# A change to a kernel

A Trainium2 kernel in raw Bass. Each change is traced through the code before it is run; then its result is given, and at the end why.

## The inputs

From the reference program:

~~~python
D_MODEL = 1024
BATCH = 1
SEQ = 256
DEPTH = 1
DEC_BATCH = 8
DEC_SEQ = 1
PAST_LEN = 2048
PAGE_SIZE = 128
GLA_HEADS = 4
GLA_DK_T = D_MODEL // 2
GLA_DV_T = D_MODEL
GLA_DK = GLA_DK_T // GLA_HEADS
GLA_DV = GLA_DV_T // GLA_HEADS
GK_RANK = 16
GATE_NORMALIZER = 16.0
GLA_CHUNK = 64
D_GMLP = D_MODEL
MIX_HEADS = 4
MIX_DH = D_GMLP // MIX_HEADS
MIX_CHUNK = 128
N_EXPERTS = 32
TOP_K = 4
D_FF = D_MODEL
SWIGLU_LIMIT = 7.0
SWIGLU_ALPHA = 1.702
MOE_BLOCK = 128
D_PLE = 256
EPS = 1e-6
SPLIT_SIZES = (GLA_DK_T, GLA_DK_T, GLA_DV_T, GLA_DV_T, GK_RANK, D_GMLP, D_GMLP, D_MODEL, D_MODEL)
N_IN = 2 * GLA_DK_T + 2 * GLA_DV_T + GK_RANK + 2 * D_GMLP + 2 * D_MODEL
kernel_name = 'gla_gmlp_moe_hybrid_step'
_drawn_inputs = setup_inputs
def setup_inputs(seed: int = 0) -> dict:
    key = jax.random.key(seed)
    ks = jax.random.split(key, 32)
    def nrm(k, shape, scale):
        return jax.random.normal(k, shape, jnp.float32) * scale
    return {
        'x_prompt': nrm(ks[0], (BATCH, SEQ, D_MODEL), 1.0),
        'x_sample': nrm(ks[1], (DEC_BATCH, DEC_SEQ, D_MODEL), 1.0),
        'state_gla': nrm(ks[2], (DEPTH, DEC_BATCH, GLA_HEADS, GLA_DK, GLA_DV), 0.5),
        'p_prompt': nrm(ks[3], (DEPTH, BATCH, SEQ, D_PLE), 1.0),
        'p_sample': nrm(ks[4], (DEPTH, DEC_BATCH, DEC_SEQ, D_PLE), 1.0),
        'norm1_g': 1.0 + nrm(ks[5], (DEPTH, D_MODEL), 0.05),
        'w_in': nrm(ks[6], (DEPTH, D_MODEL, N_IN), D_MODEL ** -0.5),
        'w_gk2': nrm(ks[7], (DEPTH, GK_RANK, GLA_DK_T), GK_RANK ** -0.5),
        'b_gk': nrm(ks[8], (DEPTH, GLA_DK_T), 0.1),
        'gla_norm_g': 1.0 + nrm(ks[9], (DEPTH, GLA_DV), 0.05),
        'v_norm_g': 1.0 + nrm(ks[10], (DEPTH, D_GMLP), 0.05),
        'v_norm_b': nrm(ks[11], (DEPTH, D_GMLP), 0.02),
        'w_sp': nrm(ks[12], (DEPTH, MIX_HEADS, MIX_CHUNK, MIX_CHUNK), MIX_CHUNK ** -0.5),
        'b_sp': 1.0 + nrm(ks[13], (DEPTH, MIX_HEADS, MIX_CHUNK), 0.1),
        'w_o': nrm(ks[14], (DEPTH, D_MODEL, D_MODEL), D_MODEL ** -0.5),
        'norm2_g': 1.0 + nrm(ks[15], (DEPTH, D_MODEL), 0.05),
        'w_router': nrm(ks[16], (DEPTH, D_MODEL, N_EXPERTS), D_MODEL ** -0.5),
        'b_router': nrm(ks[17], (DEPTH, N_EXPERTS), 0.01),
        'w_gate': nrm(ks[18], (DEPTH, N_EXPERTS, D_MODEL, D_FF), D_MODEL ** -0.5),
        'b_gate': nrm(ks[19], (DEPTH, N_EXPERTS, D_FF), 0.01),
        'w_up': nrm(ks[20], (DEPTH, N_EXPERTS, D_MODEL, D_FF), D_MODEL ** -0.5),
        'b_up': nrm(ks[21], (DEPTH, N_EXPERTS, D_FF), 0.01),
        'w_down': nrm(ks[22], (DEPTH, N_EXPERTS, D_FF, D_MODEL), D_FF ** -0.5),
        'b_down': nrm(ks[23], (DEPTH, N_EXPERTS, D_MODEL), 0.01),
        'norm3_g': 1.0 + nrm(ks[24], (DEPTH, D_MODEL), 0.05),
        'w_ple_gate': nrm(ks[25], (DEPTH, D_MODEL, D_MODEL), D_MODEL ** -0.5),
        'w_ple_proj': nrm(ks[26], (DEPTH, D_PLE, D_MODEL), D_PLE ** -0.5),
        'final_g': 1.0 + nrm(ks[27], (D_MODEL,), 0.05),
    }
def setup_inputs(seed=0):
    import zlib
    import numpy as np
    out = dict(_drawn_inputs(seed))
    spreads = {}
    factors = {'b_gate': 8.0, 'b_up': 8.0, 'b_down': 8.0, 'norm3_g': 7.173}
    for name, (base, spread) in spreads.items():
        noise = np.random.default_rng([zlib.crc32(name.encode()), seed]).standard_normal(out[name].shape)
        drawn = base * np.exp(spread * noise) if base else spread * noise
        out[name] = __import__('jax').numpy.asarray(drawn.astype(out[name].dtype))
    for name, factor in factors.items():
        out[name] = (out[name] * factor).astype(out[name].dtype)
    return out
~~~

## The kernel

This version passes the check below. Parts that the changes do not touch are left out, as marked.

~~~python
from contextlib import ExitStack
import numpy as np
import concourse.bass as bass
from concourse import mybir
F32 = mybir.dt.float32
I32 = mybir.dt.int32
U32 = mybir.dt.uint32
ALU = mybir.AluOpType
ACT = mybir.ActivationFunctionType
AX = mybir.AxisListType
P = 128
EPS = 1e-6
# ... lines 13 to 19 stand in the diff
FRONT_SLOTS = 6
# ... lines 21 to 26 stand in the diff
                y_prompt, y_sample, st_prompt, st_sample, mix_v_sample):
    L, D = x_prompt.shape[1:]
    NS = x_sample.shape[0]
    T = L + NS
    NB = L // P
    KT = D // P
    H, DK, DV = state_gla.shape[2:]
    RANK = w_gk2.shape[1]
    E = w_gate.shape[1]
    MH = w_sp.shape[1]
    DP = p_prompt.shape[3]
    PK = DP // P
    NCH = L // GLA_CHUNK
    HALF = KT // 2
    MAX_OV = T * TOP_K // CAP + 1
    LEVELS = (T - 1) // CAP
    ROUNDS = E // UNROLL
    BLOCKS = [(b, P, b * P) for b in range(NB)] + [(NB, NS, L)]
# ... lines 45 to 53 left out
    NFRONT = len(ztiles) // 2
# ... lines 55 to 80 left out
    with ctx:
        def sb(name, shape, dt=F32):
            return ctx.enter_context(nc.sbuf_tensor(name, shape, dt))
        def sem(name):
            return ctx.enter_context(nc.semaphore(name))
        bank = [ctx.enter_context(nc.psum_tensor(f"bank{i}", [P, 512], F32)) for i in range(8)]
        def view(tensor, at, *shape):
            n = int(np.prod(shape))
            v = tensor[:, at:at + n]
            if len(shape) == 1:
                return v
            names = "abcd"[:len(shape)]
            return v.rearrange("p (%s) -> p %s" % (" ".join(names), " ".join(names)),
                               **dict(zip(names[1:], shape[1:])))
        ring = sb("ring", [P, SLOTS * SLOT])
# ... lines 96 to 106 stand in the diff
        small = sb("small", [P, 128])
        ov_table = sb("ov_table", [P, 2 * MAX_OV + 1])
        ov_table_i = sb("ov_table_i", [P, 2 * MAX_OV + 1], I32)
# ... lines 110 to 114 left out
        regB = sb("regB", [P, (NB + 1) * D])
        regC = sb("regC", [P, (NB + 1) * D])
        regD = sb("regD", [P, KT * T])
        regE = sb("regE", [P, max(2 * D + H * T, (KT + 2) * T + MAX_OV * E)])
        w00 = sb("w00", [NS, MH])
        dw = sb("dw", [NS, MH * NS])
        rk = sb("rk", [P, NB + 1])
        hTv = view(hT, 0, KT, T)
# ... lines 123 to 129 stand in the diff
        def front_buffer(*shape, late=False):
            at = place[late]
# ... lines 132 to 142 left out
        kT = front_buffer(H, T)
# ... lines 144 to 150 left out
        WT = front_buffer(MH, P, late=True)
        st = front_buffer(2, H * DV, late=True)
# ... lines 153 to 159 stand in the diff
        wgk, wgk2, gkT = view(regD, 0, KT, RANK), view(regD, P, H * DK), view(regD, P + H * DK, T)
        vrows, wsp = view(regD, 1024, P), view(regD, 1024 + P, MH, P)
        p_tok = view(sb("p_tok", [P, (NB + 1) * DP]), 0, NB + 1, DP)
        vngrow, vnbrow, bspT = view(regE, 0, D), view(regE, D, D), view(regE, 2 * D, H, T)
# ... lines 164 to 171 stand in the diff
        def small_tile(n):
# ... lines 173 to 201 left out
        ld_x, ld_vec, ld_gk, ld_bias, ld_p = sem("ld_x"), sem("ld_vec"), sem("ld_gk"), sem("ld_bias"), sem("ld_p")
        ld_wsp, ld_rows, ld_router = sem("ld_wsp"), sem("ld_rows"), sem("ld_router")
        slot_loaded = [sem(f"slot_loaded{s}") for s in range(SLOTS)]
# ... lines 205 to 209 left out
        z_done, misc_done, chunk_used = sem("z_done"), sem("misc_done"), sem("chunk_used")
# ... lines 211 to 218 left out
        o_squares, o_sum, o_root, o_ready = sem("o_squares"), sem("o_sum"), sem("o_root"), sem("o_ready")
# ... lines 220 to 224 left out
        h_ready, hg_ready, hrow_done, router_done = sem("h_ready"), sem("hg_ready"), sem("hrow_done"), sem("router_done")
        h_squares, h_sum, h_root = sem("h_squares"), sem("h_sum"), sem("h_root")
# ... lines 227 to 232 stand in the diff
            sem(n) for n in ("gate_done", "gate_free", "gate_pre", "gate_act", "h3_ready"))
        ysq_ready, y_stat, y_sum, y_root, yrow_done = (
# ... lines 235 to 253 stand in the diff
        main, extra = Pass("main"), Pass("extra")
        main.used, extra.used = chunk_used, sem("extra_used")
        extra_loaded = [sem(f"extra_loaded{s}") for s in range(PER_EXPERT)]
# ... lines 257 to 262 left out
        def zbank(tile):
# ... lines 264 to 270 stand in the diff
        K3 = [(w_gate, "gate"), (w_up, "up"), (w_down, "down")]
        def chunk_source(e, c):
            w = K3[c // 4][0]
            return w[0, e, (c % 4) * 2 * P:(c % 4 + 1) * 2 * P, :].rearrange("(k p) f -> p k f", p=P)
        def chained(eng, s, base=0):
            n = [0]
            def link(ins):
                ins.then_inc(s, 1)
                n[0] += 1
                eng.wait_ge(s, base + n[0])
# ... lines 281 to 284 left out
        def _(sp):
            for b, rows, t0 in BLOCKS:
                src = x_prompt[0, t0:t0 + rows, :] if b < NB else x_sample[:, 0, :]
                sp.dma_start(x_tok[0:rows, b, :], src).then_inc(ld_x, 16)
            for n in range(NFRONT):
                kind, f = ztiles[2 * n]
                if n >= FRONT_SLOTS:
                    sp.wait_ge(z_done, 2 * (n - FRONT_SLOTS + 1))
                w = w_o[0] if kind == "wo" else w_in[0]
# ... lines 294 to 309 stand in the diff
                    sp.wait_ge(st_stored[1], 16 * NS // 2)
                load(m)
            TURN = UNROLL * PER_EXPERT
            with sp.Fori(0, ROUNDS - 1) as i:
                for r in range(SLOTS, SLOTS + TURN):
                    sp.wait_ge(chunk_used, i * TURN + (r - SLOTS + 1))
                    sp.dma_start(by_k[r % SLOTS], chunk_source(i * UNROLL + r // PER_EXPERT, r % PER_EXPERT))\
                        .then_inc(slot_loaded[r % SLOTS], 16)
# ... lines 318 to 339 stand in the diff
                dst = y_prompt[0, t0:t0 + rows, :] if b < NB else y_sample[:, 0, :]
                sp.dma_start(dst, x2[0:rows, b, :]).then_inc(y_stored, 16)
            sp.wait_ge(y_stored, 16 * len(BLOCKS))
        @block.gpsimd
        def _(pool):
            link = chained(pool, pool_step)
            pool.memset(ident[:, :], 0.0)
            pool.memset(before[:, :], 1.0)
            pool.memset(upto[:, :], 1.0)
            pool.memset(ones[:, :], 1.0)
            pool.memset(scanmask, 1.0)
            link(pool.memset(vrows, 0.0))
            pool.affine_select(out=ident[:, :], in_=ident[:, :], compare_op=ALU.not_equal, fill=1.0, base=0,
                               pattern=[[-1, P]], channel_multiplier=1)
            pool.affine_select(out=before[:, :], in_=before[:, :], compare_op=ALU.is_gt, fill=0.0, base=0,
                               pattern=[[1, P]], channel_multiplier=-1)
            pool.affine_select(out=upto[:, :], in_=upto[:, :], compare_op=ALU.is_ge, fill=0.0, base=0,
# ... lines 357 to 365 stand in the diff
            for b in range(2):
# ... lines 367 to 370 left out
            pool.tensor_copy(bspT[:, :, L:T], bspT[:, :, 0:1].to_broadcast([P, H, NS])).then_inc(bsp_ready, 1)
# ... lines 372 to 390 left out
            pool.wait_ge(z_done, zcount(("ga", KT - 1)))
            pool.memset(view(regA, 0, KT * T), 0.0)
            pool.wait_ge(misc_done, mcount(("oT", KT - 1)))
            pool.memset(x2[:, NB, :], 0.0)
# ... lines 395 to 401 stand in the diff
            pool.wait_ge(st_stored[1], 16 * NS // 2)
        @block.tensor
        def _(pe):
            mm = nc.tensor.matmul
            turn = nc.tensor.transpose
# ... lines 407 to 423 left out
            def misc_step(x):
# ... lines 425 to 434 left out
                elif kind in ("nT", "xT"):
                    src = xn if kind == "nT" else x_tok
# ... lines 437 to 440 left out
                elif kind == "gk":
                    pe.wait_ge(ld_gk, 32)
                    pe.wait_ge(misc_free["vector"], mby[:mcount(("nT", KT - 1))].count("vector"))
# ... lines 444 to 453 stand in the diff
                        ins = turn(out[:, t0:t0 + rows], p_tok[0:rows, b, f * P:(f + 1) * P], ident[0:rows, 0:rows])
                elif kind == "wsp":
# ... lines 456 to 461 left out
                elif kind in ("vT", "vgT"):
                    tile = ("v" if kind == "vT" else "vg", f)
                    pe.wait_ge(*freed(zby, z_free, zpos[tile]))
                    src = t[f % 2 + (2 if kind == "vgT" else 0)]
                    for b, rows, t0 in BLOCKS:
                        ins = turn(out[0:rows, b * P:(b + 1) * P], src[:, t0:t0 + rows], ident[:, :])
                elif kind == "kdT":
                    pe.wait_ge(gla_in_ready, 1)
                    b, rows, t0 = BLOCKS[f]
# ... lines 471 to 527 left out
                elif kind == "oT":
                    pe.wait_ge(o_ready, 2)
# ... lines 530 to 532 left out
            for x in plan:
                if x[0] == "z":
# ... lines 535 to 543 stand in the diff
                        f = i * HALF + j
                        ins = turn(bank[2 + 2 * b + i][0:rows, j * P:(j + 1) * P], hTv[:, f, t0:t0 + rows], ident[:, :])
# ... lines 546 to 558 left out
            for c in range(NB + 1):
# ... lines 560 to 622 stand in the diff
            with pe.If(n_extra > 0):
# ... lines 624 to 650 stand in the diff
                ins = mm(bank[4][:, 0:T], ones[:, :], sqT[:, k, :], start=(k == 0), stop=(k == KT - 1))
            ins.then_inc(rms_done, 1)
            for f in range(KT):
                s = (LAST + f // 2) % SLOTS
                if f % 2 == 0:
                    pe.wait_ge(slot_loaded[s], expert_loads(LAST + f // 2))
# ... lines 657 to 679 left out
        def _(dve):
# ... lines 681 to 701 left out
            for f in range(KT):
                dve.wait_ge(misc_done, mcount(("nT", f)))
                v.tensor_scalar(nT[:, f, :], mbank(("nT", f))[:, 0:T], vec(f), None, ALU.mult)\
# ... lines 705 to 711 stand in the diff
                            upto[:, :].unsqueeze(1).to_broadcast([P, MH, P]), ALU.mult).then_inc(empty("wsp"), 1)
# ... lines 713 to 932 left out
            def select(ps, item, col, w_col, offset=None):
                if offset is None:
                    at_rank = lambda b: rankv[:, b, col]
                else:
                    vlink(v.tensor_scalar(rk[:, :], rankv[:, :, col].rearrange("p b e -> p (b e)"), offset, None,
# ... lines 938 to 980 stand in the diff
            select(main, 0, bass.ds(0, 1), bass.ds(0, 1))
            for b, rows, _ in BLOCKS:
                for i in range(2):
                    c = slice(i * 512, (i + 1) * 512)
                    if b == 0 and i == 0:
                        dve.wait_ge(zeros_ready, 1)
# ... lines 987 to 998 left out
            link(v.scalar_tensor_tensor(ov_table[:, MAX_OV:2 * MAX_OV], iota_c[:, 0:MAX_OV], 1.0,
                                        ov_table[:, MAX_OV:2 * MAX_OV], ALU.add, ALU.subtract))
            link(v.tensor_scalar(ov_table[:, MAX_OV:2 * MAX_OV], ov_table[:, MAX_OV:2 * MAX_OV], float(CAP), None,
# ... lines 1002 to 1017 stand in the diff
            with dve.If(n_extra > 0):
                with dve.Fori(0, n_extra) as i:
# ... lines 1020 to 1028 stand in the diff
            link = chained(dve, tail_step)
            dve.wait_ge(main.added, (E + 1) * KT)
# ... lines 1031 to 1036 left out
            v.tensor_scalar(rb, bank[4][:, 0:T], 1.0 / D, EPS, ALU.mult, ALU.add).then_inc(rms_sum, 1)
# ... lines 1038 to 1067 left out
        def _(act):
# ... lines 1069 to 1079 left out
                          allow_slow_non_contiguous=True).then_inc(ld_wsp, 16)
            act.dma_start(wsp, w_sp[0].rearrange("h t s -> t h s")).then_inc(ld_wsp, 16)
# ... lines 1082 to 1088 stand in the diff
            act.dma_start(bspT[:, :, 0:P], b_sp.to_broadcast([P, MH, P])).then_inc(ld_rows, 16)
            act.dma_start(g2row[:, :], norm2_g.to_broadcast([P, D])).then_inc(ld_router, 16)
            act.dma_start(brrow[:, :], b_router.to_broadcast([P, E])).then_inc(ld_router, 16)
# ... lines 1092 to 1137 left out
            def misc_out(x):
# ... lines 1139 to 1163 left out
                elif kind == "so":
                    a(oST[:, :, f], p[:, 0:2 * H], ACT.Copy).then_inc(free, 1)
                    if f + 2 < NS:
                        mask_keys(f + 2)
                elif kind == "soT":
                    a(o_tok[0:NS, NB, f * 512:(f + 1) * 512], p[0:NS, :], ACT.Copy).then_inc(free, 1)
# ... lines 1170 to 1176 stand in the diff
                        a(ors[0:NS, NB * H:], ors[0:NS, NB * H:], ACT.Sqrt).then_inc(o_root, 1)
            for x in plan:
# ... lines 1179 to 1193 left out
                if x == ("z", "u", 0):
                    act.wait_ge(vn_var, 1)
                    for b, rows, _ in BLOCKS:
                        ins = a(vrs[0:rows, b:b + 1], vrs[0:rows, b:b + 1], ACT.Sqrt)
# ... lines 1198 to 1209 stand in the diff
                ins = a(hrs[0:rows, b:b + 1], hrs[0:rows, b:b + 1], ACT.Sqrt)
            ins.then_inc(h_root, 1)
            for b, rows, _ in BLOCKS:
                act.wait_ge(top_ready, b + 1)
                a(ew[0:rows, b, :], m8[0:rows, b, 0:TOP_K], ACT.Exp, bias=negm[0:rows, b:b + 1],
# ... lines 1215 to 1253 stand in the diff
            act.wait_ge(rms_sum, 1)
# ... lines 1255 to 1258 left out
            for f in range(KT):
                gate_sigmoid(f)
                if f > 0:
                    act.wait_ge(h3_sum, f)
                    a(sqT[:, f - 1, :], hTv[:, f - 1, :], ACT.Square).then_inc(ysq_ready, 1)
# ... lines 1264 to 1294 left out
~~~

## The check

Each version is built for the chip and then run in the instruction-level simulator with its race detector on. The run must end, and the outputs must be finite and agree with the reference within bounds. A version can fail by a data race, a semaphore race, a deadlock, NaN or inf, wrong values, a read of memory that it has not written, or a refusal by the build. The simulator fills memory that was never written with NaN and refuses most reads of bytes that still belong to an earlier tile. The race detector takes semaphore waits and drains, with what follows from them, as order. Queue order serves between TensorE's matmuls and transposes, except in the row-tile case below; on another engine it does not order a compute instruction's write after an earlier compute instruction's read, whatever the distance. It also counts as data races, when nothing orders them, two engines on one PSUM bank and 32-partition quadrant, reads included; two matmuls from different row tiles of one tiling mode into one bank and quadrant; and two Pool instructions in which different Q7 cores both read or both write the same 16 partitions, the cores being counted from each operand's start partition. A wait on an engine's compute instruction covers its earlier compute instructions. Most reads of SBUF or PSUM bytes last written under another tensor's name are refused, padding included.

## Change 1, to the kernel above

~~~diff
--- before.py
+++ after.py
@@ -13,7 +13,7 @@
 GLA_CHUNK = 64
 TOP_K = 4
 LIMIT, ALPHA = 7.0, 1.702
-CAP = 80
+CAP = P // 2
 GATE_NORMALIZER = 16.0
 SLOT = 2048
 SLOTS = 16
@@ -21,6 +21,7 @@
 LATE_SLOTS = 2
 PER_EXPERT = 12
 UNROLL = 4
+EXTRA_SLOT = 4
 def hybrid_step(nc, x_prompt, x_sample, state_gla, p_prompt, p_sample, norm1_g, w_in, w_gk2, b_gk, gla_norm_g,
                 v_norm_g, v_norm_b, w_sp, b_sp, w_o, norm2_g, w_router, b_router, w_gate, b_gate, w_up, b_up,
                 w_down, b_down, norm3_g, w_ple_gate, w_ple_proj, final_g,
@@ -96,11 +97,12 @@
         hT = sb("hT", [P, KT * T])
         ident = sb("ident", [P, P])
         ones = sb("ones", [P, P])
+        two_eyes = sb("two_eyes", [P, CAP])
         before = sb("before", [P, P])
         upto = sb("upto", [P, P])
         vecT = sb("vecT", [P, 40])
-        biasT = sb("biasT", [P, 3 * KT * E])
-        iota_c = sb("iota_c", [P, CAP])
+        biasT = sb("biasT", [P, 2 * KT * E])
+        iota_c = sb("iota_c", [P, P])
         iota_e = sb("iota_e", [P, E])
         rank = sb("rank", [P, (NB + 1) * (E + 1)])
         wts = sb("wts", [P, (NB + 1) * (E + 1)])
@@ -123,7 +125,7 @@
         slot = [view(ring, s * SLOT, SLOT) for s in range(SLOTS)]
         by_k = [s.rearrange("p (k f) -> p k f", k=2) for s in slot]
         by_col = [s.rearrange("p (k f) -> p k f", k=KT) for s in slot]
-        biasv = view(biasT, 0, 3, KT, E)
+        biasv = view(biasT, 0, 2, KT, E)
         rankv, wtsv = view(rank, 0, NB + 1, E + 1), view(wts, 0, NB + 1, E + 1)
         wrtv, pTv = view(wrt, 0, KT, E), view(pT, 0, PK, T)
         place = [FRONT_SLOTS * SLOT, (SLOTS - LATE_SLOTS) * SLOT]
@@ -153,7 +155,7 @@
         attmask = front_buffer(P, late=True)
         scanmask = t[4]
         nT, acc = view(regA, 0, KT, T), view(regA, 0, KT, T)
-        bias_rows = view(regB, 0, 3, D)
+        bias_rows = view(regB, 0, 2, D)
         o_tok, x2 = view(regB, 0, NB + 1, D), view(regB, 0, NB + 1, D)
         xn, vn, hgT = view(regC, 0, NB + 1, D), view(regC, 0, NB + 1, D), view(regC, 0, KT, T)
         mixT = view(regD, 0, KT, T)
@@ -164,8 +166,8 @@
         junk = view(ring, at_junk, D)
         EC = KT * CAP
         gs, us, sg, xe = (view(regC, i * EC, KT, CAP) for i in range(4))
-        Ssel, Swt = (view(regC, 4 * EC + i * (NB + 1) * CAP, NB + 1, CAP) for i in range(2))
-        yT, ye = view(regD, 0, KT, CAP), view(regD, EC, D)
+        Ssel, Swt = view(regC, 4 * EC, NB + 1, CAP), view(regC, 4 * EC + (NB + 1) * CAP, NB + 1, P)
+        y_rows, rows_sb = view(regD, 0, D), view(regD, D, D)
         pwT = view(regE, 0, KT, T)
         SWT = [view(regE, KT * T + i * T, T) for i in range(2)]
         cols = [0]
@@ -227,6 +229,7 @@
         top_ready, top_exp, sel_ready, rank_done = sem("top_ready"), sem("top_exp"), sem("sel_ready"), sem("rank_done")
         zeros_ready, x2_ready, table_ready = sem("zeros_ready"), sem("x2_ready"), sem("table_ready")
         pw_done, pw_ready = sem("pw_done"), sem("pw_ready")
+        ld_bdown, wT_done = sem("ld_bdown"), sem("wT_done")
         h2_ready, sq_ready, rms_done, rms_sum, rms_root = (
             sem(n) for n in ("h2_ready", "sq_ready", "rms_done", "rms_sum", "rms_root"))
         gate_done, gate_free, gate_pre, gate_act, h3_ready = (
@@ -235,19 +238,20 @@
             sem(n) for n in ("ysq_ready", "y_stat", "y_sum", "y_root", "yrow_done"))
         yrow_ready = {"vector": sem("yrow_ready_vector"), "scalar": sem("yrow_ready_scalar")}
         h3_sum, y_scale = sem("h3_sum"), sem("y_scale")
-        ojunk, hjunk = [kT[:, h, 0:DV] for h in range(2)], [view(regE, i * 512, 512) for i in range(4)]
+        ojunk, hjunk = [kT[:, h, 0:DV] for h in range(H)], [rows_sb[:, i * 512:(i + 1) * 512] for i in range(2)]
         tail_step = sem("tail_step")
         class Pass:
             def __init__(self, kind):
                 self.selected = sem(f"{kind}_selected")
                 self.gathered = sem(f"{kind}_gathered")
                 self.xe_ready = sem(f"{kind}_xe_ready")
+                self.rows_scalar = sem(f"{kind}_rows_scalar")
+                self.rows_vector = sem(f"{kind}_rows_vector")
+                self.turned = sem(f"{kind}_turned")
                 self.g_ready = sem(f"{kind}_g_ready")
                 self.sig_ready = sem(f"{kind}_sig_ready")
                 self.mid_ready = sem(f"{kind}_mid_ready")
-                self.y_biased = sem(f"{kind}_y_biased")
-                self.turned = sem(f"{kind}_turned")
-                self.ye_ready = sem(f"{kind}_ye_ready")
+                self.y_ready = sem(f"{kind}_y_ready")
                 self.scattered = sem(f"{kind}_scattered")
                 self.added = sem(f"{kind}_added")
                 self.vector_step = sem(f"{kind}_vector_step")
@@ -264,7 +268,7 @@
             return bank[zpos[tile] % ZBANKS]
         def mbank(x):
             return bank[ZBANKS + mpos[x] % ZBANKS]
-        FRONT_LOADS = [len(range(s, NFRONT, FRONT_SLOTS)) for s in range(FRONT_SLOTS)] + [0] * (SLOTS - FRONT_SLOTS)
+        FRONT_LOADS = [len(range(s, NFRONT + 1, FRONT_SLOTS)) for s in range(FRONT_SLOTS)] + [0] * (SLOTS - FRONT_SLOTS)
         def expert_loads(m):
             return 16 * (FRONT_LOADS[m % SLOTS] + m // SLOTS + 1)
         LAST = E * PER_EXPERT
@@ -294,16 +298,21 @@
                 c0 = zcol[kind] + f * P
                 sp.dma_start(by_col[n % FRONT_SLOTS], w[:, c0:c0 + 2 * P].rearrange("(k p) f -> p k f", p=P))\
                     .then_inc(slot_loaded[n % FRONT_SLOTS], 16)
+            sp.wait_ge(z_done, 2 * (NFRONT - FRONT_SLOTS + 1))
+            sp.dma_start(by_k[NFRONT % FRONT_SLOTS], w_ple_proj[0].rearrange("(k p) f -> p k f", p=P))\
+                .then_inc(slot_loaded[NFRONT % FRONT_SLOTS], 16)
             def load(m):
                 sp.dma_start(by_k[m % SLOTS], chunk_source(m // PER_EXPERT, m % PER_EXPERT))\
                     .then_inc(slot_loaded[m % SLOTS], 16)
             for m in range(SLOTS):
-                if m < FRONT_SLOTS:
+                if m == NFRONT % FRONT_SLOTS:
+                    sp.wait_ge(pw_done, KT)
+                elif m < FRONT_SLOTS:
                     sp.wait_ge(z_done, 2 * (max(range(m, NFRONT, FRONT_SLOTS)) + 1))
                 elif m == FRONT_SLOTS:
                     sp.wait_ge(misc_done, mcount(("so", NS - 1)))
                     sp.wait_ge(sp_stored, 16)
-                    sp.wait_ge(o_ready, 1)
+                    sp.wait_ge(o_ready, 2)
                 elif m == SLOTS - LATE_SLOTS:
                     sp.wait_ge(a_done, KT)
                     sp.wait_ge(st_stored[0], 16 * NS // 2)
@@ -318,22 +327,20 @@
             for m in range(SLOTS + TURN * (ROUNDS - 1), LAST):
                 sp.wait_ge(chunk_used, m - SLOTS + 1)
                 load(m)
+            for m in range(LAST, LAST + KT // 2):
+                sp.wait_ge(chunk_used, m - SLOTS + 1)
+                sp.dma_start(by_col[m % SLOTS], w_ple_gate[0, :, (m - LAST) * 2 * P:(m - LAST + 1) * 2 * P]
+                             .rearrange("(k p) f -> p k f", p=P)).then_inc(slot_loaded[m % SLOTS], 16)
             sp.wait_ge(table_ready, 1)
             n_extra = sp.value_load(ov_table_i[0:1, 2 * MAX_OV:2 * MAX_OV + 1], min_val=0, max_val=MAX_OV)
             with sp.If(n_extra > 0):
-                sp.wait_ge(chunk_used, LAST)
                 with sp.Fori(0, n_extra) as i:
                     e = sp.value_load(ov_table_i[0:1, bass.ds(i, 1)], min_val=0, max_val=E - 1)
                     for c in range(PER_EXPERT):
-                        sp.wait_ge(extra.used, i * PER_EXPERT + 1)
-                        sp.dma_start(by_k[c], chunk_source(e, c)).then_inc(extra_loaded[c], 16)
-            sp.wait_ge(extra.used, n_extra * PER_EXPERT + 1)
-            for m in range(LAST, LAST + 5):
-                sp.wait_ge(chunk_used, m - SLOTS + 1)
-                src = w_ple_gate[0, :, (m - LAST) * 2 * P:(m - LAST + 1) * 2 * P].rearrange("(k p) f -> p k f", p=P) \
-                    if m < LAST + 4 else w_ple_proj[0].rearrange("(k p) f -> p k f", p=P)
-                dst = by_col[m % SLOTS] if m < LAST + 4 else by_k[m % SLOTS]
-                sp.dma_start(dst, src).then_inc(slot_loaded[m % SLOTS], 16)
+                        s = EXTRA_SLOT + c
+                        sp.wait_ge(chunk_used, LAST - SLOTS + s + 1)
+                        sp.wait_ge(extra.used, i * PER_EXPERT + (c + 1))
+                        sp.dma_start(by_k[s], chunk_source(e, c)).then_inc(extra_loaded[c], 16)
             for b, rows, t0 in BLOCKS:
                 sp.wait_ge(yrow_ready["vector"], b + 1)
                 sp.wait_ge(yrow_ready["scalar"], b + 1)
@@ -357,9 +364,10 @@
                                pattern=[[1, P]], channel_multiplier=-1)
             pool.memset(scanmask[:, 0:L:GLA_CHUNK], 0.0)
             link(pool.memset(scanmask[:, L:T], 0.0))
+            pool.tensor_tensor(two_eyes[:, :], ident[:, 0:CAP], ident[:, CAP:P], ALU.add)
             link(pool.tensor_copy(attmask, upto[:, :]))
             link(pool.memset(attmask[0:GLA_CHUNK, GLA_CHUNK:P], 0.0))
-            pool.iota(iota_c[:, :], [[1, CAP]], base=0, channel_multiplier=0, allow_small_or_imprecise_dtypes=True)
+            pool.iota(iota_c[:, :], [[0, 2], [1, CAP]], base=0, channel_multiplier=0, allow_small_or_imprecise_dtypes=True)
             link(pool.iota(iota_e[:, :], [[1, E]], base=0, channel_multiplier=0, allow_small_or_imprecise_dtypes=True))
             pool.memset(rank[:, :], -1.0)
             pool.memset(wts[:, :], 0.0).then_inc(consts_ready, 1)
@@ -395,7 +403,9 @@
             pool.wait_ge(b_done, KT)
             pool.memset(SWT[1], 0.0)
             pool.wait_ge(z_done, zcount(("wo", KT - 1)))
-            pool.memset(view(regD, 0, EC), 0.0).then_inc(zeros_ready, 1)
+            pool.memset(y_rows, 0.0).then_inc(zeros_ready, 1)
+            pool.wait_ge(zeros_ready, 1)
+            pool.dma_start(y_rows[0:E, :], b_down[0]).then_inc(ld_bdown, 16)
             pool.wait_ge(vn_stored, 16)
             pool.wait_ge(sp_stored, 16)
             pool.wait_ge(st_stored[0], 16 * NS // 2)
@@ -444,10 +454,9 @@
                     for k in range(KT):
                         ins = mm(out[0:RANK, 0:T], wgk[:, k, :], nT[:, k, :], start=(k == 0), stop=(k == KT - 1))
                 elif kind == "bias":
-                    pe.wait_ge(ld_bias, 48)
-                    for j in range(12):
-                        m, ff = divmod(12 * f + j, KT)
-                        ins = turn(out[:, j * E:(j + 1) * E], bias_rows[0:E, m, ff * P:(ff + 1) * P], ident[0:E, 0:E])
+                    pe.wait_ge(ld_bias, 32)
+                    for j in range(KT):
+                        ins = turn(out[:, j * E:(j + 1) * E], bias_rows[0:E, f, j * P:(j + 1) * P], ident[0:E, 0:E])
                 elif kind == "pT":
                     pe.wait_ge(ld_p, 48)
                     for b, rows, t0 in BLOCKS:
@@ -535,9 +544,19 @@
                     z_tile(*x[1:])
                 else:
                     misc_step(x)
-            pe.wait_ge(h_ready, KT)
             for n in range(len(misc) - ZBANKS, len(misc)):
                 pe.wait_ge(*freed(mby, misc_free, n))
+            s_pw = NFRONT % FRONT_SLOTS
+            pe.wait_ge(slot_loaded[s_pw], 16 * FRONT_LOADS[s_pw])
+            for f in range(KT):
+                if f >= 4:
+                    pe.wait_ge(pw_ready, f - 3)
+                for k in range(PK):
+                    ins = mm(bank[4 + f % 4][:, 0:T], by_k[s_pw][:, k, f * P:(f + 1) * P], pTv[:, k, :],
+                             start=(k == 0), stop=(k == PK - 1))
+                ins.then_inc(pw_done, 1)
+            pe.wait_ge(h_ready, KT)
+            pe.wait_ge(pw_ready, KT)
             for b, rows, t0 in BLOCKS:
                 for i in range(2):
                     for j in range(HALF):
@@ -560,63 +579,64 @@
                 ins = mm(bank[1][:, (NB + 1) * E:(NB + 2) * E], ones[:, :], selm[:, c, :],
                          start=(c == 0), stop=(c == NB))
             ins.then_inc(rank_done, 1)
-            GB, UB, DB, XB = (0, 1), (2, 3), (4, 5), (6, 7)
-            def cols_of(f):
-                return slice((f % HALF) * CAP, (f % HALF + 1) * CAP)
-            def weights_step(ps, banks, rhs, chunks):
-                for s, loaded, value, k0 in chunks:
+            def weights_step(ps, banks, lhs, chunks):
+                for s, loaded, value, k in chunks:
                     pe.wait_ge(loaded, value)
-                    for k in (k0, k0 + 1):
-                        for f in range(KT):
-                            ins = mm(bank[banks[f // HALF]][:, cols_of(f)], by_k[s][:, k % 2, f * P:(f + 1) * P],
-                                     rhs[:, k, :], start=(k == 0 and f % HALF == 0), stop=(k == KT - 1),
-                                     skip_group_check=True)
+                    for n in range(2):
+                        for i in range(2):
+                            ins = mm(bank[banks[n]][i * CAP:(i + 1) * CAP, :], lhs[:, k + i, :],
+                                     by_k[s][:, i, n * 512:(n + 1) * 512], start=(k == 0), stop=(k == KT - 2))
                     ins.then_inc(ps.used, 1)
+            def turn_rows(ps, count, b):
+                pe.wait_ge(ps.rows_scalar, count)
+                pe.wait_ge(ps.rows_vector, count)
+                for f in range(KT):
+                    ins = mm(bank[b][:, f * CAP:(f + 1) * CAP], rows_sb[:, f * P:(f + 1) * P], two_eyes[:, :],
+                             start=True, stop=True)
+                ins.then_inc(ps.turned, 1)
             def gather(ps, item):
                 pe.wait_ge(ps.selected, item + 1)
                 for f in range(KT):
                     for b in range(NB + 1):
-                        mm(bank[XB[f // HALF]][:, cols_of(f)], x2[:, b, f * P:(f + 1) * P], Ssel[:, b, :],
+                        mm(bank[7][:, f * CAP:(f + 1) * CAP], x2[:, b, f * P:(f + 1) * P], Ssel[:, b, :],
                            start=(b == 0), stop=(b == NB))
                 for b, rows, t0 in BLOCKS:
-                    o0 = HALF * CAP + (P if b == NB else 0)
-                    ins = turn(bank[XB[b % 2]][0:CAP, o0:o0 + rows], Swt[0:rows, b, :], ident[0:rows, 0:rows])
+                    ins = turn(bank[1][:, t0:t0 + rows], Swt[0:rows, b, :], ident[0:rows, 0:rows])
                 ins.then_inc(ps.gathered, 1)
-            def turn_y(ps, n):
-                pe.wait_ge(ps.y_biased, n)
+            def scatter(ps, n, parity):
+                pe.wait_ge(ps.y_ready, n + 1)
                 for f in range(KT):
-                    ins = turn(bank[XB[f // HALF]][0:CAP, (f % HALF) * P:(f % HALF + 1) * P], yT[:, f, :], ident[:, :])
-                ins.then_inc(ps.turned, 1)
-            def scatter(ps, n, parity):
-                pe.wait_ge(ps.ye_ready, n + 1)
-                for f in range(KT):
-                    if f >= 2:
-                        pe.wait_ge(ps.added, n * KT + f - 1)
-                    mm(bank[DB[f % 2]][:, 0:T], ye[0:CAP, f * P:(f + 1) * P], SWT[parity][0:CAP, :],
+                    if f >= 4:
+                        pe.wait_ge(ps.added, n * KT + f - 3)
+                    mm(bank[4 + f % 4][:, 0:T], y_rows[:, f * P:(f + 1) * P], SWT[parity][:, :],
                        start=True, stop=True).then_inc(ps.scattered, 1)
-            def main_chunks(u, i, c):
-                r = u * PER_EXPERT + c
+            def main_chunks(u, i, c0, c1):
                 loads = 16 * UNROLL * PER_EXPERT // SLOTS
-                return (r % SLOTS, slot_loaded[r % SLOTS], i * loads + expert_loads(r), 2 * (c % 4))
+                return [(r % SLOTS, slot_loaded[r % SLOTS], i * loads + expert_loads(r), 2 * (r % 4))
+                        for r in range(u * PER_EXPERT + c0, u * PER_EXPERT + c1)]
             pe.wait_ge(x2_ready, 1)
             pe.wait_ge(zeros_ready, 1)
-            pe.sem_inc(extra.used, 1)
+            for b, rows, t0 in BLOCKS:
+                ins = turn(bank[0][0:E, t0:t0 + rows], wtsv[0:rows, b, 0:E], ident[0:rows, 0:rows])
+            ins.then_inc(wT_done, 1)
+            pe.sem_inc(extra.used, PER_EXPERT)
             gather(main, 0)
             with pe.Fori(0, ROUNDS) as i:
                 for u in range(UNROLL):
                     j = i * UNROLL + u
                     pe.wait_ge(main.xe_ready, j + 1)
-                    weights_step(main, GB, xe, [main_chunks(u, i, c) for c in range(0, 4)])
-                    turn_y(main, j + 1)
-                    weights_step(main, UB, xe, [main_chunks(u, i, c) for c in range(4, 6)])
+                    weights_step(main, (0, 1), xe, main_chunks(u, i, 0, 4))
+                    weights_step(main, (2, 3), xe, main_chunks(u, i, 4, 6))
+                    turn_rows(main, 2 * j + 1, 6)
+                    weights_step(main, (2, 3), xe, main_chunks(u, i, 6, 8))
+                    pe.wait_ge(main.g_ready, j + 1)
                     scatter(main, j, (u + 1) % 2)
-                    weights_step(main, UB, xe, [main_chunks(u, i, c) for c in range(6, 8)])
+                    turn_rows(main, 2 * j + 2, 0)
+                    pe.wait_ge(main.added, j * KT + KT)
                     gather(main, j + 1)
                     pe.wait_ge(main.mid_ready, j + 1)
-                    pe.wait_ge(main.added, j * KT + KT)
-                    weights_step(main, DB, gs, [main_chunks(u, i, c) for c in range(8, 12)])
+                    weights_step(main, (4, 5), gs, main_chunks(u, i, 8, 12))
             pe.wait_ge(main.xe_ready, E + 1)
-            turn_y(main, E + 1)
             scatter(main, E, 1)
             pe.wait_ge(table_ready, 1)
             n_extra = pe.value_load(ov_table_i[0:1, 2 * MAX_OV:2 * MAX_OV + 1], min_val=0, max_val=MAX_OV)
@@ -624,27 +644,18 @@
                 pe.wait_ge(main.added, (E + 1) * KT)
                 with pe.Fori(0, n_extra) as i:
                     def extra_chunks(c0, c1):
-                        return [(c, extra_loaded[c], i * 16 + 16, 2 * (c % 4)) for c in range(c0, c1)]
+                        return [(EXTRA_SLOT + c, extra_loaded[c], i * 16 + 16, 2 * (c % 4)) for c in range(c0, c1)]
                     gather(extra, i)
                     pe.wait_ge(extra.xe_ready, i + 1)
-                    weights_step(extra, GB, xe, extra_chunks(0, 4))
-                    weights_step(extra, UB, xe, extra_chunks(4, 8))
+                    weights_step(extra, (0, 1), xe, extra_chunks(0, 4))
+                    weights_step(extra, (2, 3), xe, extra_chunks(4, 6))
+                    turn_rows(extra, i * 2 + 1, 6)
+                    weights_step(extra, (2, 3), xe, extra_chunks(6, 8))
+                    turn_rows(extra, i * 2 + 2, 0)
                     pe.wait_ge(extra.mid_ready, i + 1)
-                    weights_step(extra, DB, gs, extra_chunks(8, 12))
-                    turn_y(extra, i + 1)
+                    weights_step(extra, (4, 5), gs, extra_chunks(8, 12))
                     scatter(extra, i, 0)
                     pe.wait_ge(extra.added, i * KT + KT)
-            loaded5 = slot_loaded[(LAST + 4) % SLOTS]
-            pe.wait_ge(loaded5, expert_loads(LAST + 4))
-            wpp = by_k[(LAST + 4) % SLOTS]
-            for f in range(KT):
-                if f >= 4:
-                    pe.wait_ge(pw_ready, f - 3)
-                for k in range(PK):
-                    ins = mm(bank[f % 4][:, 0:T], wpp[:, k, f * P:(f + 1) * P], pTv[:, k, :],
-                             start=(k == 0), stop=(k == PK - 1))
-                ins.then_inc(pw_done, 1)
-            pe.wait_ge(pw_ready, KT)
             pe.wait_ge(h2_ready, KT)
             for k in range(KT):
                 pe.wait_ge(sq_ready, k + 1)
@@ -705,7 +716,7 @@
                     .then_inc(empty(("nT", f)), 1)
             for i in range(2):
                 dve.wait_ge(misc_done, mcount(("bias", i)))
-                v.tensor_copy(biasT[:, i * 12 * E:(i + 1) * 12 * E], mbank(("bias", i))[:, 0:12 * E])\
+                v.tensor_copy(biasT[:, i * KT * E:(i + 1) * KT * E], mbank(("bias", i))[:, 0:KT * E])\
                     .then_inc(empty(("bias", i)), 1)
             dve.wait_ge(misc_done, mcount("wsp"))
             v.tensor_tensor(WT, mbank("wsp")[:, 0:MH * P].rearrange("p (h t) -> p h t", h=MH),
@@ -938,43 +949,36 @@
                                           ALU.subtract))
                     at_rank = lambda b: rk[:, b:b + 1]
                 for b in range(NB + 1):
-                    v.tensor_scalar(Ssel[:, b, :], iota_c[:, :], at_rank(b), None, ALU.is_equal)
+                    v.tensor_scalar(Ssel[:, b, :], iota_c[:, 0:CAP], at_rank(b), None, ALU.is_equal)
                 for b in range(NB + 1):
                     ins = v.tensor_scalar(Swt[:, b, :], iota_c[:, :], at_rank(b), wtsv[:, b, w_col],
                                           ALU.is_equal, ALU.mult)
                 ins.then_inc(ps.selected, 1)
             def through(ps, item, chunks):
-                return item * PER_EXPERT + (chunks + (ps is extra))
-            def halves(banks):
-                for i in range(2):
-                    yield slice(i * HALF, (i + 1) * HALF), \
-                        bank[banks[i]][:, 0:HALF * CAP].rearrange("p (f c) -> p f c", f=HALF)
-            def bias_of(m, fs, col):
-                return biasv[:, m, fs, col].to_broadcast([P, HALF, CAP])
-            def gate_half(ps, item, col):
-                dve.wait_ge(ps.used, through(ps, item, 4))
-                for fs, p in halves((0, 1)):
-                    ins = v.tensor_tensor(gs[:, fs, :], p, bias_of(0, fs, col), ALU.add)
-                vlink(ins)
+                return item * PER_EXPERT + (chunks + (PER_EXPERT if ps is extra else 0))
+            def rows_out(ps, item, chunks, b):
+                dve.wait_ge(ps.used, through(ps, item, chunks))
+                v.tensor_copy(rows_sb[:, 512:1024], bank[b][:, :]).then_inc(ps.rows_vector, 1)
+            def biased(out, b, m, col):
+                v_in = bank[b][:, 0:EC].rearrange("p (f c) -> p f c", f=KT)
+                return v.tensor_tensor(out, v_in, biasv[:, m, :, col].to_broadcast([P, KT, CAP]), ALU.add)
+            def gate_step(ps, item, col):
+                rows_out(ps, item, 4, 1)
+                dve.wait_ge(ps.turned, 2 * item + 1)
+                vlink(biased(gs, 6, 0, col))
                 v.tensor_scalar(gs, gs, LIMIT, None, ALU.min).then_inc(ps.g_ready, 1)
-            def up_half(ps, item, col):
-                dve.wait_ge(ps.used, through(ps, item, 8))
-                for fs, p in halves((2, 3)):
-                    ins = v.tensor_tensor(us[:, fs, :], p, bias_of(1, fs, col), ALU.add)
-                vlink(ins)
+            def silu_step(ps, item):
+                dve.wait_ge(ps.sig_ready, item + 1)
+                vlink(v.tensor_tensor(sg, gs, sg, ALU.mult))
+            def up_step(ps, item, col):
+                dve.wait_ge(ps.turned, 2 * item + 2)
+                vlink(biased(us, 0, 1, col))
                 vlink(v.tensor_scalar(us, us, LIMIT, -LIMIT, ALU.min, ALU.max))
-                vlink(v.scalar_tensor_tensor(us, us, 1.0, gs, ALU.add, ALU.mult))
-                dve.wait_ge(ps.sig_ready, item + 1)
-                v.tensor_tensor(gs, us, sg, ALU.mult).then_inc(ps.mid_ready, 1)
-            def y_bias(ps, item, col):
-                dve.wait_ge(ps.used, through(ps, item, 12))
-                for fs, p in halves((4, 5)):
-                    ins = v.tensor_tensor(yT[:, fs, :], p, bias_of(2, fs, col), ALU.add)
-                ins.then_inc(ps.y_biased, 1)
+                v.scalar_tensor_tensor(gs, us, 1.0, sg, ALU.add, ALU.mult).then_inc(ps.mid_ready, 1)
             def add_y(ps, n):
                 for f in range(KT):
                     dve.wait_ge(ps.scattered, n * KT + f + 1)
-                    v.tensor_tensor(acc[:, f, :], acc[:, f, :], bank[4 + f % 2][:, 0:T], ALU.add)\
+                    v.tensor_tensor(acc[:, f, :], acc[:, f, :], bank[4 + f % 4][:, 0:T], ALU.add)\
                         .then_inc(ps.added, 1)
             STEPS = 4
             vlink = chained(dve, main.vector_step)
@@ -1002,16 +1006,16 @@
                                  ALU.mult))
             link(v.tensor_copy(ov_table[:, 2 * MAX_OV:2 * MAX_OV + 1], nov_end[:, E - 1:E]))
             v.tensor_copy(ov_table_i[:, :], ov_table[:, :]).then_inc(table_ready, 1)
-            dve.sem_inc(main.y_biased, 1)
             with dve.Fori(0, ROUNDS) as i:
                 for u in range(UNROLL):
                     j = i * UNROLL + u
                     vlink = chained(dve, main.vector_step, base=j * STEPS)
-                    gate_half(main, j, bass.ds(j, 1))
+                    gate_step(main, j, bass.ds(j, 1))
                     select(main, j + 1, bass.ds(j + 1, 1), bass.ds(j + 1, 1))
+                    silu_step(main, j)
+                    rows_out(main, j, 8, 3)
                     add_y(main, j)
-                    up_half(main, j, bass.ds(j, 1))
-                    y_bias(main, j, bass.ds(j, 1))
+                    up_step(main, j, bass.ds(j, 1))
                     assert vlink.count[0] == STEPS
             add_y(main, E)
             n_extra = dve.value_load(ov_table_i[0:1, 2 * MAX_OV:2 * MAX_OV + 1], min_val=0, max_val=MAX_OV)
@@ -1020,9 +1024,10 @@
                     e = dve.value_load(ov_table_i[0:1, bass.ds(i, 1)], min_val=0, max_val=E - 1)
                     vlink = chained(dve, extra.vector_step, base=i * (STEPS + 1))
                     select(extra, i, bass.ds(e, 1), bass.ds(e, 1), ov_table[:, bass.ds(i + MAX_OV, 1)])
-                    gate_half(extra, i, bass.ds(e, 1))
-                    up_half(extra, i, bass.ds(e, 1))
-                    y_bias(extra, i, bass.ds(e, 1))
+                    gate_step(extra, i, bass.ds(e, 1))
+                    silu_step(extra, i)
+                    rows_out(extra, i, 8, 3)
+                    up_step(extra, i, bass.ds(e, 1))
                     assert vlink.count[0] == STEPS + 1
                     add_y(extra, i)
                     dve.wait_ge(extra.added, i * KT + KT)
@@ -1082,7 +1087,7 @@
             for b, rows, t0 in BLOCKS:
                 src = p_prompt[0, 0, t0:t0 + rows, :] if b < NB else p_sample[0, :, 0, :]
                 act.dma_start(p_tok[0:rows, b, :], src).then_inc(ld_p, 16)
-            for m, x in enumerate((b_gate, b_up, b_down)):
+            for m, x in enumerate((b_gate, b_up)):
                 act.dma_start(bias_rows[0:E, m, :], x[0]).then_inc(ld_bias, 16)
             act.dma_start(vngrow, v_norm_g.to_broadcast([P, D])).then_inc(ld_rows, 16)
             act.dma_start(vnbrow, v_norm_b.to_broadcast([P, D])).then_inc(ld_rows, 16)
@@ -1170,7 +1175,7 @@
                     if f == 1:
                         act.wait_ge(*freed(mby, misc_free, mpos[x]))
                         for h in range(H):
-                            ins = a(hjunk[h][0:NS, 0:DV], o_tok[0:NS, NB, h * DV:(h + 1) * DV], ACT.Square,
+                            ins = a(ojunk[h][0:NS, :], o_tok[0:NS, NB, h * DV:(h + 1) * DV], ACT.Square,
                                     accum_out=oss[0:NS, NB * H + h:NB * H + h + 1])
                         ins.then_inc(o_squares, 1)
                         act.wait_ge(o_sum, 2)
@@ -1198,12 +1203,15 @@
                     ins.then_inc(vn_root, 1)
                     act.wait_ge(o_sum, 1)
                     a(ors[:, 0:NB * H], ors[:, 0:NB * H], ACT.Sqrt).then_inc(o_root, 1)
+            for f in range(KT):
+                act.wait_ge(pw_done, f + 1)
+                a(pwT[:, f, :], bank[4 + f % 4][:, 0:T], ACT.Copy).then_inc(pw_ready, 1)
             for b, rows, _ in BLOCKS:
                 for i in range(2):
                     act.wait_ge(hrow_done, 2 * b + i + 1)
-                    if b == 2:
-                        act.wait_ge(h_squares, 4)
-                    a(hjunk[(2 * b + i) % 4][0:rows, :], bank[2 + 2 * b + i][0:rows, :], ACT.Square,
+                    if b > 0:
+                        act.wait_ge(h_squares, 2 * b + i - 1)
+                    a(hjunk[(2 * b + i) % 2][0:rows, :], bank[2 + 2 * b + i][0:rows, :], ACT.Square,
                       accum_out=hss[0:rows, 2 * b + i:2 * b + i + 1]).then_inc(h_squares, 1)
             act.wait_ge(h_sum, 1)
             for b, rows, _ in BLOCKS:
@@ -1215,39 +1223,43 @@
                   accum_out=esum[0:rows, b:b + 1]).then_inc(top_exp, 1)
             def gathered_out(ps, item, parity):
                 act.wait_ge(ps.gathered, item + 1)
-                for i in range(2):
-                    a(xe[:, i * HALF:(i + 1) * HALF, :],
-                      bank[6 + i][:, 0:HALF * CAP].rearrange("p (f c) -> p f c", f=HALF), ACT.Copy)
-                for b, rows, t0 in BLOCKS:
-                    o0 = HALF * CAP + (P if b == NB else 0)
-                    ins = a(SWT[parity][0:CAP, t0:t0 + rows], bank[6 + b % 2][0:CAP, o0:o0 + rows], ACT.Copy)
-                ins.then_inc(ps.xe_ready, 1)
-            def turned_out(ps, n):
-                act.wait_ge(ps.turned, n + 1)
-                for i in range(2):
-                    ins = a(ye[0:CAP, i * 512:(i + 1) * 512], bank[6 + i][0:CAP, :], ACT.Copy)
-                ins.then_inc(ps.ye_ready, 1)
+                a(xe, bank[7][:, 0:EC].rearrange("p (f c) -> p f c", f=KT), ACT.Copy)
+                a(SWT[parity], bank[1][:, 0:T], ACT.Copy).then_inc(ps.xe_ready, 1)
+            def rows_out(ps, item, chunks, b):
+                base = PER_EXPERT if ps is extra else 0
+                act.wait_ge(ps.used, item * PER_EXPERT + (chunks + base))
+                a(rows_sb[:, 0:512], bank[b][:, :], ACT.Copy).then_inc(ps.rows_scalar, 1)
             def sigmoid(ps, item):
                 act.wait_ge(ps.g_ready, item + 1)
                 a(sg, gs, ACT.Sigmoid, scale=ALPHA).then_inc(ps.sig_ready, 1)
+            def y_out(ps, item):
+                base = PER_EXPERT if ps is extra else 0
+                act.wait_ge(ps.used, item * PER_EXPERT + (PER_EXPERT + base))
+                for i in range(2):
+                    ins = a(y_rows[:, i * 512:(i + 1) * 512], bank[4 + i][:, :], ACT.Copy)
+                ins.then_inc(ps.y_ready, 1)
+            act.wait_ge(wT_done, 1)
+            link(a(SWT[1][0:E, :], bank[0][0:E, 0:T], ACT.Copy))
+            act.wait_ge(ld_bdown, 16)
+            act.sem_inc(main.y_ready, 1)
             gathered_out(main, 0, 0)
             with act.Fori(0, ROUNDS) as i:
                 for u in range(UNROLL):
                     j = i * UNROLL + u
-                    turned_out(main, j)
+                    rows_out(main, j, 4, 0)
                     sigmoid(main, j)
+                    rows_out(main, j, 8, 2)
                     gathered_out(main, j + 1, (u + 1) % 2)
-            turned_out(main, E)
+                    y_out(main, j)
             act.wait_ge(table_ready, 1)
             n_extra = act.value_load(ov_table_i[0:1, 2 * MAX_OV:2 * MAX_OV + 1], min_val=0, max_val=MAX_OV)
             with act.If(n_extra > 0):
                 with act.Fori(0, n_extra) as i:
                     gathered_out(extra, i, 0)
+                    rows_out(extra, i, 4, 0)
                     sigmoid(extra, i)
-                    turned_out(extra, i)
-            for f in range(KT):
-                act.wait_ge(pw_done, f + 1)
-                a(pwT[:, f, :], bank[f % 4][:, 0:T], ACT.Copy).then_inc(pw_ready, 1)
+                    rows_out(extra, i, 8, 2)
+                    y_out(extra, i)
             for f in range(KT):
                 act.wait_ge(h2_ready, f + 1)
                 a(sqT[:, f, :], hTv[:, f, :], ACT.Square).then_inc(sq_ready, 1)
~~~

### Trace

1. The hunks in the diff's order.
- `CAP` 80 to 64; new `EXTRA_SLOT = 4`.
- New `two_eyes` [128, 64]; `biasT` holds 2 matrices; `iota_c` has 128 columns.
- `bias_rows` holds 2 matrices. regC: `Swt` is 128 wide. regD: `y_rows` and `rows_sb` replace `yT` and `ye`.
- New semaphores `ld_bdown`, `wT_done`, and per pass `rows_scalar`, `rows_vector`, `y_ready`. `ojunk` has 4 parts of `kT`; `hjunk` moves to `rows_sb`.
- SP: `w_ple_proj` becomes front load `NFRONT`; `w_ple_gate` loads come before the extras; extras use slots 4 to 15.
- Pool: `two_eyes`, the `iota` pattern, `y_rows` memset, DMA of `b_down`.
- PE: bias transposes, early `pw` on banks 4-7, experts with 64-row halves, `turn_rows`, `scatter` on banks 4-7.
- DVE: `rows_out`, `gate_step`, `silu_step`, `up_step`.
- ACT: early `pwT`, `rows_out`, `y_out`, start of `main.y_ready`.

2. Sizes. T = 264, KT = 8, EC = 512, MAX_OV = 1056//64+1 = 17. In regC (3072 columns) the four EC views end at 2048, `Ssel` at 2240, `Swt` at 2624. regD has 2112 columns and `rows_sb` ends at 2048. regE takes max(3104, 2640 + 544) = 3184 columns. The visible SBUF change is about +64 +64 -256 +96 columns and a few for `ov_table`, which is net shrinkage. All views fit.

3. Front loads. Eight projections give 4+4+8+8+8+8+8+8 = 56 tiles, and `wo` adds 8, so NFRONT = 32 and the extra load lands in slot 32 % 6 = 2. Its prior load is n = 26, freed at z_done 54, and `2 * (NFRONT - FRONT_SLOTS + 1)` is 54. `FRONT_LOADS` becomes 6,6,6,5,5,5, sum 33. PE waits 96 on slot 2. Expert chunk m = 2 then waits `pw_done, KT`, so slot 2 is not overwritten while read. Does that wait block SP for ever? `pw` needs the plan, misc evacuations and ACT's `pw_ready`, none of which needs an expert chunk. It closes.

4. Early `pw`. Banks 4-7 are the misc banks (assuming ZBANKS is 4); `pe.wait_ge(*freed(mby, misc_free, n))` over the last four precedes the first matmul, and reuse of a bank waits for `pw_ready, f - 3`. The `pT` evacuation belongs to a misc item: either PE waited on its bank before reusing it, or it is in the last four (the reuse wait itself is in left-out lines). `pwT` covers regE 0..2111, over `vngrow`, `vnbrow` and the start of `bspT`. Their consumers feed the mixing result that the `wo` tiles read, and `pw_done` comes after those on PE. `pe.wait_ge(pw_ready, KT)` frees banks 4-7 before the h transposes write banks 2-7. `hjunk` has left regE, so `pwT` survives that phase.

5. Scratch. `hjunk` has two parts: for b = 1, i = 0 the wait is h_squares ≥ 1, square 0 having used the same part; the last, b = 2, i = 1, waits 4, and square 3 used part 1. `rows_sb` lies on `mixT`, whose last PE reads precede `hrow_done`. For `soT`, ACT waits on `freed(mby, misc_free, mpos[x])`, its own copy, which covers its earlier writes to `ojunk`. Columns 0..255 of `kT` are prompt keys, and the sample squares follow the prompt ones. SP now waits `o_ready, 2` before slot 6 is overwritten, which follows those squares. The indices of the prompt squares are in left-out lines.

6. Bias path. `ld_bias` is 32 for two DMAs; eight transposes of 32 columns give 256, copied to `biasT` at i·256. The down bias becomes `wts`ᵀ rows times `b_down` rows. Pool zeroes `y_rows` after the last `wo` tile, waits `zeros_ready`, then loads rows 0:32. PE waits `zeros_ready` (which also covers the `SWT[1]` memset) before `wT_done`; ACT links its copy into `SWT[1][0:E]`, waits `ld_bdown, 16`, then does `sem_inc(main.y_ready, 1)`. So `scatter(main, 0, 1)` reads 128 initialised rows on both operands. Overflow tokens need no bias later, as `wts` carries the weight of every rank. How `wts` is filled is in left-out lines; `select` reads it as the weight.

7. Arithmetic. In `weights_step`, k takes 0, 2, 4, 6; even k go to partitions 0:64 and odd k to 64:128. `start` clears two quadrants for each half; the Trainium skill's PSUM page gives the zero region as the bank times the quadrants written, so the halves do not clear each other. Both halves use all 128 rows, so no two row tiles meet. `two_eyes[p, c]` is 1 at p = c and p = c + 64, so `turn_rows` transposes and sums the halves. Pool forms it after the `link` that completes the `ident` selects. `iota_c` repeats 0..63 twice, so `SWT` has equal halves and `scatter` sums both. Bank 7 takes 8·64 = 512 columns; each f group finishes before the next begins, so clearing bits loses nothing. `gs` ends as (us + 1)·g·sigmoid, as formerly.

8. Trip j = 0. PE waits xe_ready 1, so bank 0 (`wT`) and bank 1 (`SWT`) are evacuated. Gate fills banks 0 and 1; the fourth chunk releases ACT on bank 0 and DVE on bank 1. Up chunks 4 and 5 fill banks 2 and 3. `turn_rows(1, 6)` waits both row semaphores at 1. DVE reads bank 6, raises g_ready to 1, and only then `scatter` may write bank 6. Bank 7 was freed by xe_ready. `turn_rows(2, 0)` needs the rows_out(8) pair; DVE reaches its own after `sig_ready`, which ACT gives without needing `scatter`. Added 8 then permits `gather(1)` into bank 7; bank 1's reader is covered by rows_vector. `up_step` gives mid_ready 1 and down fills banks 4 and 5. No cycle arises.

9. Middle trip j = 5. Gate on bank 0 follows mid_ready 5, from DVE's instruction after its bank 0 read. Banks 2 and 3 follow rows counts of 10. `scatter` uses parity 0, item 4's, and waits y_ready 6, which `y_out(4)` supplies: 1 + 5. ACT overwrites `SWT[0]` with item 6 after `gathered` 7, behind that scatter. `rows_sb` is rewritten at used 64, after `turn_rows(10)`, and at used 68, after `turn_rows(11)`. `sg` is rewritten only after g_ready 6, behind DVE's last read.

10. Could `gs` be rewritten while down reads it? DVE waits turned 2j + 1, queued behind the previous down matmuls, which complete in order. `Ssel` and `Swt` are likewise rewritten after the turn that follows the last gather. vlinks per trip are 1 + 1 + 2 = 4, and 5 with the extra select, matching both asserts.

11. Last trip and extras. j = 31 gathers sentinel column 32 (rank -1). `scatter(main, 32, 1)` waits y_ready 33; item 31 has parity 1. Slots: LAST = 384; gate loads use slots 0-3, extras 4-15, and slot s waits chunk_used 369 + s, its last expert use. `extra.used` starts at 12; i = 1, c = 0 waits 13, its chunk's use in item 0. DVE and ACT add the same 12. `mid_ready` and `y_ready` cover banks 4-7 before the extra scatter. The tail's slots 0-3 expect 24 + 1 expert-phase loads plus the front ones, which match.

12. Names. ACT's `link` and the register form `2 * item` rest on left-out lines and builder behaviour; no printed line contradicts them, so the verdict does not rest on them. The `iota` pattern counts 2·64 elements for 128 outputs.

13. No fault was met. The riskiest new access is `scatter` writing banks 4-7 while bank 6 may hold the turned gate; `pe.wait_ge(main.g_ready, j + 1)` closes it. The forecast is a pass, with the left-out definitions as remaining doubt.

Verdict before the run: it passes the check (chance of passing: 80 in 100).

### Result

The version passed the check.

## Why change 1 passed

A near version failed with a data race:

~~~text
RaceCondition: Serialization hazard (Pool instruction with Q7 core 4 reading SBUF partitions 64-79 then Pool instruction with Q7 core 0 reading SBUF partitions 64-79): the earlier instruction is Pool instruction #13 and engine Pool is only synchronized with Pool instructions through #11 when the current instruction issues; two Q7 cores both reading, or both writing, the same 16 SBUF partitions at the same time can corrupt data and hang the Pool engine (seen on trn2 hardware). Make the Pool engine wait for the earlier instruction's completion before it issues the current one.
Earlier instruction:
[cut]
~~~

From that version to this one:

~~~diff
--- before.py
+++ after.py
@@ -356,12 +356,7 @@
             pool.memset(ones[:, :], 1.0)
             pool.memset(scanmask, 1.0)
-            pool.memset(two_eyes[:, :], 0.0)
             link(pool.memset(vrows, 0.0))
             pool.affine_select(out=ident[:, :], in_=ident[:, :], compare_op=ALU.not_equal, fill=1.0, base=0,
                                pattern=[[-1, P]], channel_multiplier=1)
-            for i in range(2):
-                rows = slice(i * CAP, (i + 1) * CAP)
-                pool.affine_select(out=two_eyes[rows, :], in_=two_eyes[rows, :], compare_op=ALU.not_equal, fill=1.0,
-                                   base=0, pattern=[[-1, CAP]], channel_multiplier=1)
             pool.affine_select(out=before[:, :], in_=before[:, :], compare_op=ALU.is_gt, fill=0.0, base=0,
                                pattern=[[1, P]], channel_multiplier=-1)
@@ -370,4 +365,5 @@
             pool.memset(scanmask[:, 0:L:GLA_CHUNK], 0.0)
             link(pool.memset(scanmask[:, L:T], 0.0))
+            pool.tensor_tensor(two_eyes[:, :], ident[:, 0:CAP], ident[:, CAP:P], ALU.add)
             link(pool.tensor_copy(attmask, upto[:, :]))
             link(pool.memset(attmask[0:GLA_CHUNK, GLA_CHUNK:P], 0.0))
~~~

The easiest place to break was how `two_eyes` is built on Pool. The rule, from the message and the check, is this: in two unsynchronised Pool instructions, no two different Q7 cores may both read, or both write, the same 16 partitions. Cores are counted from each operand's start partition.

The near version filled `two_eyes` by halves. `two_eyes[rows, :]` with `rows = slice(i * CAP, (i + 1) * CAP)` starts at partition 64 for i = 1, so core 0 reads partitions 64-79. The `ident` select starts at partition 0, so its core 4 reads those same partitions. It comes after the linked `vrows` memset, and no link stands between it and the half selects. It is therefore likely #13 of the message, with the second half's select as the current instruction.

This version has `pool.tensor_tensor(two_eyes[:, :], ident[:, 0:CAP], ident[:, CAP:P], ALU.add)`. The slices cut columns only, so both inputs and the output start at partition 0 and each core stays on its own 16 partitions. It also follows `link(pool.memset(scanmask[:, L:T], 0.0))`, whose wait covers the `ident` select. The sum has ones at p = c and p = c + 64, as `turn_rows` needs.

On a chip. No chip run of this version is shown, and a pass in the simulator leaves that open.

The trace in hindsight. The forecast was right. No step tested Pool operands for start partitions. Step 7 gave the values of `two_eyes` and the covering `link`, but not why its cores cannot collide. The bank 6 order that step 13 ranked first does close, by `g_ready`.

Step 2 is false in "+64 +64 -256 +96". `iota_c` grows from 80 to 128 columns, which is +48. `regE` grows from max(3104, 2640 + 448) = 3104 to 3184, which is +80. The visible sum is +64 +48 -256 +80 = -64 columns, plus 6 in each overflow table, so shrinkage stands.

Steps 4, 5, 6 and 12 rested partly on left-out lines. The pass settles for the checker the reuse of misc banks, ACT's `link` and the register form of `2 * item`.

To carry over. When a change adds Pool instructions on partition slices, count the Q7 cores from each operand's start partition and compare with neighbouring Pool instructions back to the last wait or drain that covers Pool's own earlier instructions. Forming the table from full-height column slices keeps every core on its own partitions.
